# A change to a kernel

A Trainium2 kernel in raw Bass. Each change is traced through the code before it is run; then its result is given, and at the end why.

## The inputs

From the reference program:

~~~python
D_MODEL = 1024
BATCH = 1
SEQ = 1024
DEPTH = 1
DEC_BATCH = 8
DEC_SEQ = 16
PAST_LEN = 1024
CHUNK = 64
ML_HEADS = 4
ML_DH = D_MODEL // ML_HEADS
ML_W = ML_HEADS * ML_DH
CONV_CH = D_MODEL
CONV_W = 31
CONV_BUF = CONV_W - 1
XA_HEADS = 4
XA_DH = D_MODEL // XA_HEADS
XA_W = XA_HEADS * XA_DH
MEM_LEN = 256
N_BRANCH = 3
BRANCH_W = 1024
D_FF = -(-8 * D_MODEL // (3 * 256)) * 256
IN_SIZES = (ML_W, ML_W, ML_W, ML_W, ML_HEADS, ML_HEADS, 2 * CONV_CH, XA_W, N_BRANCH * D_MODEL)
N_IN = sum(IN_SIZES)
IN_SPLITS = tuple(int(s) for s in np.cumsum(IN_SIZES)[:-1])
RMS_EPS = 1e-6
LN_EPS = 1e-5
kernel_name = "hybrid_mlstm_conformer_memxattn_stream_step"
_drawn_inputs = setup_inputs
def setup_inputs(seed: int = 0) -> dict:
    key = jax.random.key(seed)
    ks = jax.random.split(key, 32)
    nrm = lambda k, shape, s: jax.random.normal(k, shape, jnp.float32) * s
    gain = lambda k, shape: 1.0 + 0.05 * jax.random.normal(k, shape, jnp.float32)
    f_bias = jnp.linspace(3.0, 6.0, ML_HEADS, dtype=jnp.float32)[None, :] + nrm(ks[0], (DEPTH, ML_HEADS), 0.1)
    i_bias = nrm(ks[1], (DEPTH, ML_HEADS), 0.1)
    return {
        "x_prompt": nrm(ks[2], (BATCH, SEQ, D_MODEL), 1.0),
        "x_sample": nrm(ks[3], (DEC_BATCH, DEC_SEQ, D_MODEL), 1.0),
        "mem_prompt": nrm(ks[4], (BATCH, MEM_LEN, D_MODEL), 1.0),
        "state_mlstm_c": nrm(ks[5], (DEPTH, DEC_BATCH, ML_HEADS, ML_DH, ML_DH), ML_DH ** -0.5),
        "state_mlstm_n": nrm(ks[6], (DEPTH, DEC_BATCH, ML_HEADS, ML_DH), 0.1),
        "state_mlstm_m": nrm(ks[7], (DEPTH, DEC_BATCH, ML_HEADS), 0.5),
        "state_conv": nrm(ks[8], (DEPTH, DEC_BATCH, CONV_BUF, CONV_CH), 0.5),
        "cache_mem_k": nrm(ks[9], (DEPTH, DEC_BATCH, MEM_LEN, XA_HEADS, XA_DH), 1.0),
        "cache_mem_v": nrm(ks[10], (DEPTH, DEC_BATCH, MEM_LEN, XA_HEADS, XA_DH), 1.0),
        "norm_mix_pre": gain(ks[11], (DEPTH, D_MODEL)),
        "norm_mix_post": gain(ks[12], (DEPTH, D_MODEL)),
        "norm_ffn_pre": gain(ks[13], (DEPTH, D_MODEL)),
        "norm_ffn_post": gain(ks[14], (DEPTH, D_MODEL)),
        "w_in": nrm(ks[15], (DEPTH, D_MODEL, N_IN), D_MODEL ** -0.5),
        "b_gate": jnp.concatenate([i_bias, f_bias], axis=-1),
        "mlstm_head_norm": gain(ks[16], (DEPTH, ML_W)),
        "conv_w": nrm(ks[17], (DEPTH, CONV_W, CONV_CH), CONV_W ** -0.5),
        "conv_b": nrm(ks[18], (DEPTH, CONV_CH), 0.02),
        "conv_ln_g": gain(ks[19], (DEPTH, CONV_CH)),
        "conv_ln_b": nrm(ks[20], (DEPTH, CONV_CH), 0.02),
        "mem_norm": gain(ks[21], (DEPTH, D_MODEL)),
        "w_mem_kv": nrm(ks[22], (DEPTH, D_MODEL, 2 * XA_W), D_MODEL ** -0.5),
        "w_branch": nrm(ks[23], (DEPTH, N_BRANCH, BRANCH_W, D_MODEL), BRANCH_W ** -0.5),
        "w_out": nrm(ks[24], (DEPTH, D_MODEL, D_MODEL), D_MODEL ** -0.5),
        "w_ffn_in": nrm(ks[25], (DEPTH, D_MODEL, 2 * D_FF), D_MODEL ** -0.5),
        "w_ffn_out": nrm(ks[26], (DEPTH, D_FF, D_MODEL), D_FF ** -0.5),
    }
def setup_inputs(seed=0):
    import zlib
    import numpy as np
    out = dict(_drawn_inputs(seed))
    spreads = {}
    factors = {'conv_ln_b': 4.655}
    for name, (base, spread) in spreads.items():
        noise = np.random.default_rng([zlib.crc32(name.encode()), seed]).standard_normal(out[name].shape)
        drawn = base * np.exp(spread * noise) if base else spread * noise
        out[name] = __import__('jax').numpy.asarray(drawn.astype(out[name].dtype))
    for name, factor in factors.items():
        out[name] = (out[name] * factor).astype(out[name].dtype)
    return out
~~~

## The kernel

This version passes the check below. Parts that the changes do not touch are left out, as marked.

~~~python
from contextlib import ExitStack
import concourse.bass as bass
from concourse import mybir
F32 = mybir.dt.float32
F32R = mybir.dt.float32r
ACT = mybir.ActivationFunctionType
ALU = mybir.AluOpType
AX_X = mybir.AxisListType.X
P = 128
D = 1024
KT = D // P
SEQ = 1024
NB, TS = 8, 16
NTOK = SEQ + NB * TS
NT = NTOK // P
NPT = SEQ // P
TC = NTOK // 3
H, DH = 4, 256
# ... lines 19 to 38 left out
class Steps:
    def __init__(self, eng, sem):
        self.eng, self.sem, self.base, self.n = eng, sem, 0, 0
    def mark(self, ins):
        ins.then_inc(self.sem, 1)
        self.n += 1
    def wait(self, back=0):
        self.eng.wait_ge(self.sem, self.base + self.n - back)
# ... lines 47 to 56 left out
def hybrid_step(nc, a, o):
    ctx = ExitStack()
    with ctx:
        def sb(name, shape, dt=F32, scope=ctx):
            return scope.enter_context(nc.sbuf_tensor(name, shape, dt))
        def sem(name):
            return ctx.enter_context(nc.semaphore(name))
# ... lines 64 to 66 left out
        ident = sb("ident", [P, P])
# ... lines 68 to 87 left out
        x_in = sb("x_in", [P, 2, D], F32, s_norm)
        sq = sb("sq", [P, D], F32, s_norm)
        x_s = sb("x_s", [P, 2, D], F32, s_norm)
# ... lines 91 to 96 left out
        hist_in = stage[0:4 * CB, :, 0:D]
# ... lines 98 to 126 left out
        q_in, k_in = sb("q_in", [P, 2, KT, P], F32, s_ml), sb("k_in", [P, 2, KT, P], F32, s_ml)
        v_in, o_in = sb("v_in", [P, KT, P], F32, s_ml), sb("o_in", [P, KT, P], F32, s_ml)
        v1 = sb("v1", [P, H, E1], F32, s_ml)
        oy = sb("oy", [P, 2, H, DH], F32, s_ml)
        kw = sb("kw", [P, H, DH], F32, s_ml)
        decay = sb("decay", [P, H, P], F32, s_ml)
        sT = sb("sT", [P, H, P], F32, s_ml)
        num = sb("num", [P, H, E1], F32, s_ml)
        C_T = sb("C_T", [P, H, 2, E1], F32, s_ml)
        y_T = sb("y_T", [P, 2, 4, P], F32, s_ml)
        den, rden, ssq, hr0, hr, hs = (sb(n, [P, H], F32, s_ml) for n in ("den", "rden", "ssq", "hr0", "hr", "hs"))
        qm = sb("qm", [P, 2, NB * (P + TS)], F32, s_ml)
        Cb_T = sb("Cb_T", [P, 2, 2, E1], F32, s_ml)
        v_own = sb("v_own", [P, 2, DH], F32, s_ml)
        n_in = y_T[0:NB * H, 0, 0:2].rearrange("p k c -> p (k c)")
        n_T = sb("n_T", [P, 2, NB * H], F32, s_ml)
        n_cols = sb("n_cols", [P, KT], F32, s_ml)
        n_row = o_in[0:KT, 0]
        keep8 = sb("keep8", [NB, H], F32, s_ml)
        s_ml.close()
        s_ff = ExitStack()
        m_hi, m_lo = sb("m_hi", [P, KT, TC], F32R, s_ff), sb("m_lo", [P, KT, TC], F32R, s_ff)
        mix_in = sb("mix_in", [P, KT, TC], F32, s_ff)
        x2 = sb("x2", [P, 3, D], F32, s_ff)
        nat = sb("nat", [P, 3, D], F32, s_ff)
        post = sb("post", [P, 2, D], F32, s_ff)
        ff_tmp = sb("ff_tmp", [P, 4, TC], F32, s_ff)
        n_ss, n_v, n_r = (sb(n, [P, 9], F32, s_ff) for n in ("n_ss", "n_v", "n_r"))
        oT, th = ff_tmp[:, 0:2], ff_tmp[:, 2:4]
        n_junk = ff_tmp[:].rearrange("p a n -> p (a n)")[:, 0:D]
        nT = u_tail[:].rearrange("p k n -> p (k n)")[:, 0:D].rearrange("p (n k c) -> p n k c", n=2, k=4)
        s_ff.close()
        s_xa = ExitStack()
        xq_in = sb("xq_in", [P, 2, KT, P], F32, s_xa)
        mk_T, mv = sb("mk_T", [P, KT, MEM], F32, s_xa), sb("mv", [P, 2, D], F32, s_xa)
# ... lines 162 to 169 stand in the diff
        gate_in = sb("gate_in", [P, 2, NTOK], F32, s_br)
        part_out = sb("part_out", [P, 2, NTOK], F32, s_br)
        s_ln = ExitStack()
        cT = sb("cT", [P, KT, NTOK], F32, s_ln)
        ln_x = sb("ln_x", [P, KT, TC], F32, s_ln)
        ln_r = sb("ln_r", [P, TC], F32, s_ln)
        s_ln.close()
        prev_in = sb("prev_in", [P, 2, NTOK], F32, s_br)
        s_br.close()
        proj_d = nc.dram_tensor("proj_d", (NPROJ, P, NTOK), F32, kind="Internal").ap()
        conv_d = nc.dram_tensor("conv_d", (KT, P, NTOK), F32, kind="Internal").ap()
        kvT_d = nc.dram_tensor("kvT_d", (2 * KT, P, MEM), F32, kind="Internal").ap()
        part_d = nc.dram_tensor("part_d", (KT, P, NTOK), F32, kind="Internal").ap()
        early_sems = ExitStack()
        early = []
        def early_sem(name):
            early.append(early_sems.enter_context(nc.semaphore(name)))
            return early[-1]
        def clear_early(eng):
            eng.sem_clear(range(min(x.num for x in early), max(x.num for x in early) + 1))
        w_loaded = [sem(f"w_loaded{s}") for s in range(RAW)]
        w_hi_done, w_lo_done, w_used = sem("w_hi_done"), sem("w_lo_done"), sem("w_used")
        phase_done = sem("phase_done")
        act_steps, dve_steps, pool_steps = sem("act_steps"), sem("dve_steps"), sem("pool_steps")
        st = {}
        w_in_v = a["w_in"][0].rearrange("(k p) c -> p k c", p=P)
        w_kv_v = a["w_mem_kv"][0].rearrange("(k p) c -> p k c", p=P)
        w_br_v = a["w_branch"][0].rearrange("b (k p) c -> b p k c", p=P)
        w_out_v = a["w_out"][0].rearrange("(k p) c -> p k c", p=P)
        w_fi_v = a["w_ffn_in"][0].rearrange("(k p) c -> p k c", p=P)
        w_fo_v = a["w_ffn_out"][0].rearrange("(z k p) c -> z p k c", p=P, k=FK)
        def load_w(sp, u, s, src, kt=KT):
            if not isinstance(u, int) or u >= RAW:
                sp.wait_ge(w_lo_done, u - RAW + 1)
# ... lines 204 to 226 left out
        wif_lo_done = sem("wif_lo_done")
        vec_loaded, tap_loaded, hist_loaded, wif_loaded = (early_sem(n) for n in ("vec_loaded", "tap_loaded", "hist_loaded", "wif_loaded"))
        consts_ready, vec_T, vec_copied, hist_Tr = (early_sem(n) for n in ("consts_ready", "vec_T", "vec_copied", "hist_Tr"))
        wif_zero, wif_hi_done = sem("wif_zero"), sem("wif_hi_done")
# ... lines 231 to 260 left out
        def pool_norm(pool):
# ... lines 262 to 266 left out
            for t, v in ((ident[:], 0.0), (sel[:], 0.0), (later[:], 0.0), (own[:], 1.0), (minus_half[:], -0.5), (ln_eps[:], LN_EPS)):
                steps.mark(nc.gpsimd.memset(t, v))
            steps.wait()
            steps.mark(nc.gpsimd.affine_select(out=ident[:], in_=ident[:], compare_op=ALU.not_equal, fill=1.0, base=0,
# ... lines 271 to 345 left out
        def pe_norm(pe):
            pe.wait_ge(consts_ready, 1)
            pe.wait_ge(vec_loaded, 7 * 16)
            nc.tensor.transpose(PS[:, 5, 0:7 * KT], vec_in[:], ident[0:7 * KT, 0:7 * KT])
            pe.wait_ge(tap_loaded, 16)
            for g in range(2):
                last = nc.tensor.transpose(PS[:, 5, 64 + 124 * g:188 + 124 * g], tap_in[:, g], ident[0:124, 0:124])
            last.then_inc(vec_T, 1)
            pe.wait_ge(hist_loaded, 16)
            for n, bank in enumerate((6, 7, 4, 5)):
                if bank == 5:
                    pe.wait_ge(vec_copied, 1)
                for q in range(4):
                    k = 4 * (n % 2) + q
                    last = nc.tensor.transpose(PS[:, bank, 120 * q:120 * (q + 1)], hist_in[:, n // 2, k * P:(k + 1) * P], ident[0:120, 0:120])
                last.then_inc(hist_Tr, 1)
            def turn(t, b):
                pe.wait_ge(x_scaled, t + 1)
                for h in range(2):
                    if not isinstance(t, int) or t > 1:
                        pe.wait_ge(x_gained, 2 * (t - 2) + h + 1)
                    for q in range(4):
                        last = nc.tensor.transpose(PS[:, 2 * b + h, P * q:P * (q + 1)], x_s[:, b, P * (4 * h + q):P * (4 * h + q + 1)], ident[:])
# ... lines 369 to 376 left out
        def dve_norm(dve):
            steps = st["dve"] = Steps(dve, dve_steps)
            steps.mark(nc.vector.memset(mean_mat[:], 1.0 / D))
# ... lines 380 to 390 left out
            def scale(t, b):
                dve.wait_ge(x_sq, t + 1)
                nc.vector.tensor_scalar(x_r0[:, b:b + 1], x_ss[:, b:b + 1], 1.0 / D, RMS_EPS, ALU.mult, ALU.add).then_inc(x_var, 1)
# ... lines 394 to 461 left out
        def pe_memkv(pe):
            def turn(j, b):
# ... lines 464 to 466 left out
                for z in range(2):
                    last = nc.tensor.transpose(PS[:, 2 + b, P * z:P * (z + 1)], kv_T[:, b, P * z:P * (z + 1)], ident[:])
# ... lines 469 to 484 left out
        state_m_loaded, wif_used, gate_read = sem("state_m_loaded"), sem("wif_used"), sem("gate_read")
        g_dve, g_act, gate_turned, gates_done, m_stored = sem("g_dve"), sem("g_act"), sem("gate_turned"), sem("gates_done"), sem("m_stored")
        p_copied = sem("p_copied")
        stage_stored = [sem("stage_stored0"), sem("stage_stored1")]
        glu_loaded, c_stored = [sem("glu_loaded0"), sem("glu_loaded1")], [sem("c_stored0"), sem("c_stored1")]
        conv_done = sem("conv_done")
        cT_loaded, tail_turned, tail_read, tail_stored, hist_moved = sem("cT_loaded"), sem("tail_turned"), sem("tail_read"), sem("tail_stored"), sem("hist_moved")
        ln_mean, ln_centred, ln_sq, ln_var, ln_std, ln_scaled, ln_z, ln_tanh, ln_y, ln_hi, ln_lo = (
            sem(n) for n in ("ln_mean", "ln_centred", "ln_sq", "ln_var", "ln_std", "ln_scaled", "ln_z", "ln_tanh", "ln_y", "ln_hi", "ln_lo"))
        tail_p, tail_s = part_out[0:CB, 0, 0:D], part_out[:, 1, 0:D]
# ... lines 495 to 630 left out
        def pe_proj(pe):
# ... lines 632 to 648 left out
            for n in range(2):
                for q in range(4):
                    t = 4 * n + q
                    last = nc.tensor.transpose(PS[:, 6 + n, P * q:P * (q + 1)], g_rows[:, P * t:P * (t + 1)], ident[:])
                last.then_inc(gate_turned, 1)
            pe.wait_ge(gate_read, 2)
            nc.tensor.transpose(PS[:, 6, 0:P], g_rows[:, P * NPT:NTOK], ident[:])
# ... lines 656 to 661 left out
            for g in range(2):
                for h in range(2):
                    if g:
                        pe.wait_ge(tail_read, h + 1)
                    for q in range(4):
                        k = 4 * h + q
                        out = PS[0:CB, 6 + h, P * q:P * (q + 1)] if g == 0 else PS[:, 6 + h, P * q:P * (q + 1)]
                        last = nc.tensor.transpose(out, u_tail[:, k, 0:CB] if g == 0 else u_tail[:, k, CB:CB + P], ident[:])
# ... lines 670 to 800 left out
        gate_loaded, part_stored = [sem("gate_loaded0"), sem("gate_loaded1")], [sem("part_stored0"), sem("part_stored1")]
        part_done, part_mul = sem("part_done"), sem("part_mul")
        prev_loaded = [sem("prev_loaded0"), sem("prev_loaded1")]
# ... lines 804 to 831 left out
                    split_hi(act, U_BR + KT * n + RAW * i + s + SPLIT, U_BR // RAW + 2 * n + i + (s + SPLIT) // RAW, (s + SPLIT) % RAW)
        def pool_branch(pool, n):
            with pool.Fori(0, 2) as i:
                for s in range(RAW):
                    split_lo(pool, U_BR + KT * n + RAW * i + s + SPLIT, (s + SPLIT) % RAW)
        def pe_branch(pe, n, ready, count):
            pe.wait_ge(ready, count)
            def body(i):
                for s in range(RAW):
                    J = KT * n + RAW * i + s
                    if not isinstance(J, int) or J > 1:
                        pe.wait_ge(part_done, J - 1)
                    use_unit(pe, U_BR + J, s, banks(s % 2), a_hi, a_lo)
            br_laps(pe, n, body)
        def dve_branch(dve, n):
            def body(i):
                for s in range(RAW):
                    J = KT * n + RAW * i + s
                    lap = 2 * n + i
                    dve.wait_ge(w_used, U_BR + J + 1)
                    dve.wait_ge(gate_loaded[s % 2], 16 * (2 * lap + s // 2 + 1))
                    if not isinstance(J, int) or J > 1:
                        dve.wait_ge(part_stored[s % 2], 16 * (2 * lap + s // 2))
                    nc.vector.scalar_tensor_tensor(out=thirds(part_out[:, s % 2]), in0=thirds(gate_in[:, s % 2]), scalar=1.0,
                                                   in1=PS[:, 3 * (s % 2):3 * (s % 2) + 3, 0:TC], op0=ALU.add,
                                                   op1=ALU.mult).then_inc(part_mul if n else part_done, 1)
                    if n:
                        dve.wait_ge(part_mul, J - KT + 1)
                        dve.wait_ge(prev_loaded[s % 2], 16 * (2 * (lap - 2) + s // 2 + 1))
                        nc.vector.tensor_tensor(part_out[:, s % 2], part_out[:, s % 2], prev_in[:, s % 2], ALU.add).then_inc(part_done, 1)
            br_laps(dve, n, body)
        qk_loaded, vo_loaded = [sem("qk_loaded0"), sem("qk_loaded1")], sem("vo_loaded")
        (ml_M, ml_S, ml_turn, ml_D, ml_exp, ml_v1, ml_kw, ml_o, ml_sT, ml_intra, ml_U, ml_inter, ml_num, ml_rden, ml_sq,
         ml_var, ml_pow, ml_y, ml_upd, ml_state, ml_yT, ml_gain, ml_hi, ml_lo, ml_init) = (
# ... lines 866 to 878 stand in the diff
        def ml_tiles(eng, chunk, steps=None, per=0):
            chunk(0, 0, 0)
            with eng.Fori(0, (NPT - 2) // 2) as i:
                if steps:
                    steps.enter(i, 2 * per)
                chunk(2 * i + 1, 1, i)
                chunk(2 * i + 2, 0, i + 1)
            if steps:
                steps.leave((NPT - 2) // 2)
            chunk(NPT - 1, 1, (NPT - 1) // 2)
        def sp_mlstm(sp):
            def tiles(first, t):
                return proj_d[first:first + KT, :, tok(t)].rearrange("k p n -> p k n")
            def load(t, b):
                if not isinstance(t, int) or t > 0:
                    sp.wait_ge(ml_turn, 3 * t)
                sp.dma_start(v_in[:], tiles(VV, t)).then_inc(vo_loaded, 16)
                sp.dma_start(o_in[:], tiles(OO, t)).then_inc(vo_loaded, 16)
                if not isinstance(t, int) or t > 1:
                    sp.wait_ge(ml_inter, H * (t - 1))
                sp.dma_start(q_in[:, b], tiles(QQ, t)).then_inc(qk_loaded[b], 16)
                sp.dma_start(k_in[:, b], tiles(KK, t)).then_inc(qk_loaded[b], 16)
            sp.dma_start(n_in, a["state_mlstm_n"][0].rearrange("b h d -> (b h) d")).then_inc(n_loaded, 16)
            load(0, 0)
            load(1, 1)
            with sp.Fori(0, (NPT - 2) // 2) as i:
                load(2 * i + 2, 0)
                load(2 * i + 3, 1)
            load(SB, 0)
            sp.wait_ge(ml_turn, 3 * (SB + 1))
            sp.dma_start(nb_in, a["state_mlstm_n"][0]).then_inc(n_loaded, 16)
            sp.wait_ge(ml_inter, H * NPT)
# ... lines 911 to 926 stand in the diff
            sp.wait_ge(nu_new, 1)
            sp.dma_start(o["s_n"][0], nb_in).then_inc(fin_stored, 16)
            sp.wait_ge(nf_copied, 3)
            sp.dma_start(o["p_n"][0, 0].rearrange("h (z p) -> (h z) p", z=2), n_row).then_inc(fin_stored, 16)
            for h in range(H):
                sp.wait_ge(fc_copied, h + 1)
                sp.dma_start(c_dram(o["p_c"], 0, h), fc_out(h)).then_inc(fin_stored, 16)
            sp.wait_ge(fin_stored, 16 * (2 + H))
            for b in range(2):
                sp.wait_ge(cb_stored[b], 16 * NB * H // 2 + 16)
        def fc_out(h):
            return (q_in if h < 2 else k_in)[:, 0].rearrange("p (n z a) c -> p n z (a c)", n=2, z=2)[:, h % 2]
        def pe_mlstm(pe):
            def scores(t, b, uses):
                first = isinstance(t, int) and t == 0
                def state_read(banks):
                    if not first:
                        pe.wait_ge(ml_state, KT * (t - 1) + banks)
                state_read(2)
                for h in range(H):
                    last = nc.tensor.matmul(PS[:, 1, P * h:P * (h + 1)], sel[:, h], M_rows[:, tok(t)], start=True, stop=True)
                last.then_inc(ml_M, 1)
                pe.wait_ge(qk_loaded[b], 32 * (uses + 1))
                for h in range(H):
                    for z in range(2):
                        last = nc.tensor.matmul(PS[:, 0, P * h:P * (h + 1)], k_in[:, b, 2 * h + z], q_in[:, b, 2 * h + z],
                                                start=z == 0, stop=z == 1)
                last.then_inc(ml_S, 1)
                pe.wait_ge(vo_loaded, 32 * (t + 1))
                for n, src in enumerate((v_in, o_in, k_in[:, b])):
                    state_read(4 + 2 * n)
                    for k in range(KT):
                        last = nc.tensor.transpose(PS[:, 2 + 2 * n + k // 4, P * (k % 4):P * (k % 4 + 1)], src[:, k], ident[:])
                    last.then_inc(ml_turn, 1)
                pe.wait_ge(ml_v1, t + 1)
                if not first:
                    y_turn(t - 1, 1 - b)
                pe.wait_ge(ml_sT, t + 1)
                for h in range(H):
                    if h == 2 and not first:
                        pe.wait_ge(ml_gain, 2 * t)
                    nc.tensor.matmul(PS[:, h, 0:E1], sT[:, h], v1[:, h], start=True, stop=True).then_inc(ml_intra, 1)
            def y_turn(t, b):
                pe.wait_ge(ml_y, t + 1)
                for n in range(2):
                    for q in range(4):
                        k = 4 * n + q
                        last = nc.tensor.transpose(PS[:, 2 + n, P * q:P * (q + 1)], oy[:, b, k // 2, P * (k % 2):P * (k % 2 + 1)], ident[:])
                    last.then_inc(ml_yT, 1)
            def chunk(t, b, uses):
                scores(t, b, uses)
                pe.wait_ge(ml_o, t + 1)
                pe.wait_ge(ml_kw, t + 1)
                if isinstance(t, int) and t == 0:
                    pe.wait_ge(ml_init, 1)
                for h in range(H):
                    for z in range(2):
                        last = nc.tensor.matmul(PS[:, 4 + h, 0:E1], q_in[:, b, 2 * h + z], C_T[:, h, z], start=z == 0, stop=z == 1)
                    last.then_inc(ml_inter, 1)
                for h in range(H):
                    if h < 2:
                        pe.wait_ge(ml_U, H * t + 2 * (h + 1))
                    else:
                        pe.wait_ge(ml_num, H * t + 2 * (h - 1))
                    for z in range(2):
                        nc.tensor.matmul(PS[:, 2 * h + z, 0:E1], kw[:, h, P * z:P * (z + 1)], v1[:, h], start=True, stop=True).then_inc(ml_upd, 1)
            pe.wait_ge(n_loaded, 16)
            for z in range(2):
                last = nc.tensor.transpose(PS[:, 2, 32 * z:32 * (z + 1)], n_in[:, P * z:P * (z + 1)], ident[0:32, 0:32])
            nc.tensor.transpose(PS[0:NB, 2, 64:64 + H], keep_r[:, NPT:NSEG], ident[0:H, 0:H]).then_inc(nf_turn, 1)
            pe.wait_ge(nf_copied, 1)
            ml_tiles(pe, chunk)
            scores(SB, 0, SB // 2)
            pe.wait_ge(ml_o, SB + 1)
            pe.wait_ge(ml_kw, SB + 1)
            pe.wait_ge(ml_U, H * (SB + 1))
            with pe.Fori(0, H) as h:
# ... lines 1004 to 1015 stand in the diff
                    r = NB * h + b
                    if b < NB - 1:
                        state_turn(b + 1)
                    pe.wait_ge(sc_own, r + 1)
                    if b > 1:
                        pe.wait_ge(sc_new, r - 1)
                    for z in range(2):
                        last = nc.tensor.matmul(PS[:, 2 + b % 2, DH * z:DH * (z + 1)], v_own[:, b % 2, P * z:P * (z + 1)],
                                                kw[:, bass.ds(h, 1)].rearrange("p h d -> p (h d)"), start=True, stop=True)
                    last.then_inc(sc_upd, 1)
                    pe.wait_ge(sc_CT, r + 3)
                    for z in range(2):
                        last = nc.tensor.matmul(PS[:, 4, 0:E1], qm[:, z, P * b:P * (b + 1)], Cb_T[:, b % 2, z],
                                                start=b == 0 and z == 0, stop=b == NB - 1 and z == 1)
                last.then_inc(ml_inter, 1)
            for h in range(H):
                last = nc.tensor.matmul(PS[0:NB, 6 + h // 2, DH * (h % 2):DH * (h % 2 + 1)], own[:], kw[:, h], start=True, stop=True)
            last.then_inc(nu_done, 1)
            pe.wait_ge(nf_copied, 2)
            nc.tensor.transpose(PS[0:KT, 5, 0:P], n_cols[:], ident[:]).then_inc(nf_turn, 1)
            def final_state(h):
                if h > 1:
                    pe.wait_ge(fc_copied, h - 1)
                for ze in range(2):
                    for zd in range(2):
                        last = nc.tensor.transpose(PS[:, h % 2, DH * ze + P * zd:DH * ze + P * (zd + 1)],
                                                   C_T[:, h, zd, P * ze:P * (ze + 1)], ident[:])
                last.then_inc(fc_turn, 1)
            final_state(0)
            final_state(1)
            y_turn(SB, 0)
            final_state(2)
            final_state(3)
# ... lines 1049 to 1105 left out
        def keep_col(h, s):
            if isinstance(s, int) and isinstance(h, int):
                return keep_b[:, h, s:s + 1]
            if isinstance(h, int):
                return keep_b[:, h, bass.ds(s, 1)]
            return keep_b[:, bass.ds(h, 1), s:s + 1].rearrange("p h s -> p (h s)")
# ... lines 1112 to 1124 left out
        def dve_mlstm(dve):
# ... lines 1126 to 1166 left out
            def chunk(t, b, uses):
# ... lines 1168 to 1171 left out
                for h in range(H):
                    for z in range(2):
                        dve.wait_ge(ml_upd, KT * t + 2 * h + z + 1)
                        nc.vector.scalar_tensor_tensor(out=C_T[:, h, z], in0=C_T[:, h, z], scalar=keep_col(h, t), in1=PS[:, 2 * h + z, 0:E1],
                                                       op0=ALU.mult, op1=ALU.add).then_inc(ml_state, 1)
                rows(t, b)
            steps.mark(nc.vector.memset(C_T[:], 0.0))
            steps.mark(nc.vector.memset(v1[:, :, DH:E1], 1.0))
            steps.link(nc.vector.memset(qm[:], 0.0))
            dve.sem_inc(ml_init, 1)
            dve.wait_ge(nf_turn, 1)
            steps.mark(nc.vector.tensor_copy(n_T[:].rearrange("p z n -> p (z n)"), PS[:, 2, 0:2 * NB * H]))
            nc.vector.tensor_copy(keep8[:], PS[0:NB, 2, 64:64 + H]).then_inc(nf_copied, 1)
            ml_tiles(dve, chunk, steps, 3)
            dve.wait_ge(ml_state, KT * NPT)
            nc.vector.tensor_copy(n_cols[:].rearrange("p (h z) -> p h z", h=H), C_T[:, :, :, DH]).then_inc(nf_copied, 1)
            front(SB, 0, 1)
            dve.sem_inc(sc_CT, 2)
            for b in range(2):
                dve.sem_inc(cb_stored[b], 16)
            with dve.Fori(0, H) as h:
                for z in range(2):
                    last = nc.vector.tensor_copy(qm[:, z].rearrange("p (b r) -> p b r", b=NB)[:, :, 0:TS],
                                                 q_in[:, 0, bass.ds(2 * h + z, 1)].rearrange("p k (b r) -> p (k b) r", b=NB))
                last.then_inc(sc_qm, 1)
                for b in range(NB):
                    r = NB * h + b
                    if b > 1:
                        dve.wait_ge(sc_upd, r - 1)
                    nc.vector.tensor_scalar(v_own[:, b % 2], v1[:, bass.ds(h, 1), 0:DH].rearrange("p h d -> p (h d)"), own[:, b:b + 1], None,
                                            ALU.mult).then_inc(sc_own, 1)
                    if b:
                        new_state(dve, h, b - 1)
                new_state(dve, h, NB - 1)
                inter(SB, h, 4, H * SB + h + 1)
            dve.wait_ge(nu_done, 1)
            dve.wait_ge(n_loaded, 32)
            for h in range(H):
                last = nc.vector.scalar_tensor_tensor(out=nb_in[:, h], in0=nb_in[:, h], scalar=keep8[:, h:h + 1],
                                                      in1=PS[0:NB, 6 + h // 2, DH * (h % 2):DH * (h % 2 + 1)], op0=ALU.mult, op1=ALU.add)
            last.then_inc(nu_new, 1)
            dve.wait_ge(nf_turn, 2)
            nc.vector.tensor_copy(n_row, PS[0:KT, 5, 0:P]).then_inc(nf_copied, 1)
            denominators(SB)
            rows(SB, 0)
            gain(SB)
        def new_state(dve, h, b):
# ... lines 1219 to 1230 stand in the diff
            sp.dma_start(mk_T[:], kvT_d[0:KT].rearrange("k p m -> p k m")).then_inc(mkv_loaded, 16)
            sp.dma_start(mv[:], o["p_mem_v"][0, 0].rearrange("(z m) h d -> m z (h d)", m=P)).then_inc(mkv_loaded, 16)
            def load(t, b):
                if not isinstance(t, int) or t > 1:
                    sp.wait_ge(xa_S, t - 1)
                sp.dma_start(xq_in[:, b], proj_d[XQ:XQ + KT, :, tok(t)].rearrange("k p n -> p k n")).then_inc(xq_loaded[b], 16)
            def cache(name, b, slot):
                v = a[name][0].rearrange("b (z m) h d -> b m z (h d)", m=P)
                v = v[b] if isinstance(b, int) else v[bass.ds(b, 1)].rearrange("b m z c -> (b m) z c")
                sp.dma_start(cache_in[:, slot], v).then_inc(cache_loaded[slot], 16)
            load(0, 0)
            load(1, 1)
            with sp.Fori(1, NPT // 2) as i:
# ... lines 1244 to 1262 stand in the diff
                if not isinstance(t, int) or t > 1:
                    pe.wait_ge(xa_exp, t - 1)
                for h in range(H):
                    for z in range(2):
                        last = nc.tensor.matmul(PS[:, 2 * b + h // 2, MEM * (h % 2):MEM * (h % 2 + 1)], xq_in[:, b, 2 * h + z],
                                                mk_T[:, 2 * h + z], start=z == 0, stop=z == 1)
                last.then_inc(xa_S, 1)
            def p_turn(t, b):
                pe.wait_ge(xa_p, t + 1)
                if not isinstance(t, int) or t > 0:
                    pe.wait_ge(xa_copied, t)
                for m in range(2):
                    for h in range(H):
                        last = nc.tensor.transpose(PS[:, 4 + m, P * h:P * (h + 1)], prob[:, b, h, P * m:P * (m + 1)], ident[:])
                last.then_inc(xa_pT, 1)
            def out(t, b):
                pe.wait_ge(xa_copied, t + 1)
                if not isinstance(t, int) or t > 0:
                    pe.wait_ge(xa_half, 2 * t)
                for k in range(KT):
                    for m in range(2):
                        last = nc.tensor.matmul(PS[:, 6 + k // 4, P * (k % 4):P * (k % 4 + 1)], mv[:, m, P * k:P * (k + 1)],
                                                prob_T[:, b, m, k // 2], start=m == 0, stop=m == 1)
                last.then_inc(xa_y, 1)
            pe.wait_ge(mkv_loaded, 32)
            scores(0, 0, 0)
            scores(1, 1, 0)
            p_turn(0, 0)
            scores(2, 0, 1)
            p_turn(1, 1)
            out(0, 0)
            scores(3, 1, 1)
            p_turn(2, 0)
            out(1, 1)
            with pe.Fori(2, NPT // 2) as i:
                for b in range(2):
                    t = 2 * i + b
                    scores(t, b, i)
                    p_turn(t - 1, 1 - b)
                    out(t - 2, b)
            p_turn(NPT - 1, 1)
            out(NPT - 2, 0)
            out(NPT - 1, 1)
            pe.wait_ge(xa_half, 2 * NPT)
            pe.wait_ge(xa_exp, NPT)
            def k_turn(b, s, lap):
                pe.wait_ge(cache_loaded[s], 16 * (lap + 1))
                for g in range(2):
                    if not isinstance(b, int) or b > 0:
                        pe.wait_ge((ck_a, ck_d)[g], b)
                    for q in range(4):
                        k = 4 * g + q
                        for m in range(2):
                            last = nc.tensor.transpose(PS[:, 4 + k // 2, MEM * (k % 2) + P * m:MEM * (k % 2) + P * (m + 1)],
                                                       cache_in[:, s, m, P * k:P * (k + 1)], ident[:])
                    last.then_inc(ck_turn, 1)
            def k_scores(b, s, first=False, end=False):
                pe.wait_ge(ck_a, b + 1)
                pe.wait_ge(ck_d, b + 1)
                pe.wait_ge(ck_q, b + 1)
                for k in range(KT):
                    h = k // 2
                    last = nc.tensor.matmul(PS[:, h // 2, MEM * (h % 2):MEM * (h % 2 + 1)], xqm[:, s, k], ck_T[s][:, k],
# ... lines 1326 to 1345 stand in the diff
                                                    prob_T[:, 0, m, k // 2, bass.ds(TS * b, TS)], start=m == 0, stop=m == 1)
                    last.then_inc(cv_used, 1)
        def act_xattn(act):
            def probs(t, b, ready):
                act.wait_ge(xa_max, t + 1)
                if not isinstance(t, int) or t > 1:
                    act.wait_ge(xa_pT, t - 1)
                for h in range(H):
                    last = nc.scalar.activation(prob[:, b, h], PS[:, 2 * b + h // 2, MEM * (h % 2):MEM * (h % 2 + 1)], ACT.Exp,
                                                bias=smax[:, b, h:h + 1], accum_out=ssum[:, b, h:h + 1])
                last.then_inc(xa_exp, 1)
            def turned(t, b):
                act.wait_ge(xa_pT, t + 1)
                if not isinstance(t, int) or t > 1:
                    act.wait_ge(xa_y, t - 1)
                nc.scalar.copy(prob_T[:, b].rearrange("p m h j -> p m (h j)"), PS[:, 4:6]).then_inc(xa_copied, 1)
            def hi(t):
                for n in range(2):
                    act.wait_ge(xa_half, 2 * t + n + 1)
                    act.wait_ge(gates_done, 1)
                    nc.scalar.copy(A_hi[:, 4 * n:4 * n + 4, tok(t)], xa_T[:, n]).then_inc(xa_hi, 1)
            probs(0, 0, 0)
            probs(1, 1, 0)
            turned(0, 0)
            for t in (2, 3):
                probs(t, t % 2, 0)
                turned(t - 1, 1 - t % 2)
                hi(t - 2)
            with act.Fori(2, NPT // 2) as i:
                for b in range(2):
                    t = 2 * i + b
                    probs(t, b, 0)
                    turned(t - 1, 1 - b)
                    hi(t - 2)
# ... lines 1380 to 1382 left out
            def keys(b, s):
                act.wait_ge(ck_turn, 2 * b + 1)
# ... lines 1385 to 1406 left out
        def dve_xattn(dve):
# ... lines 1408 to 1442 left out
            def own_queries(b, s):
                if not isinstance(b, int) or b > 1:
                    dve.wait_ge(ck_used, b - 1)
                steps.link(nc.vector.memset(xqm[:, s], 0.0))
                c = slice(TS * b, TS * (b + 1)) if isinstance(b, int) else bass.ds(TS * b, TS)
                nc.vector.tensor_copy(xqm[:, s, :, c], xq_in[:, 0, :, c]).then_inc(ck_q, 1)
            def keys(b, s):
                dve.wait_ge(ck_turn, 2 * b + 2)
# ... lines 1451 to 1463 left out
            half(SB, cv_used, NB)
        early_sems.close()
        x2_loaded, post_loaded, mix_loaded, y_stored = sem("x2_loaded"), sem("post_loaded"), [sem(f"mix_loaded{r}") for r in range(4)], sem("y_stored")
        mix_hi, mix_lo = sem("mix_hi"), sem("mix_lo")
        f_copied, f_turned, f_nat = sem("f_copied"), sem("f_turned"), sem("f_nat")
        n_sq, n_var, n_pow, n_post, n_x2, n_xs, n_turned, n_gain, n_hi, n_lo, n_y = (
            sem(n) for n in ("n_sq", "n_var", "n_pow", "n_post", "n_x2", "n_xs", "n_turned", "n_gain", "n_hi", "n_lo", "n_y"))
        f_th, f_v, f_g, f_hi, f_lo = sem("f_th"), sem("f_v"), sem("f_g"), sem("f_hi"), sem("f_lo")
# ... lines 1472 to 1530 left out
        def pe_ffn(pe):
            def turn(third, c, b):
# ... lines 1533 to 1535 left out
                for n in range(3):
                    last = nc.tensor.transpose(PS[:, 6 + b, P * n:P * (n + 1)], oT[:, b, P * n:P * (n + 1)], ident[:])
                last.then_inc(f_turned, 1)
            def third_of(third, last):
# ... lines 1540 to 1546 left out
                for n in range(3):
                    pe.wait_ge(n_xs, 3 * third + n + 1)
                    for h in range(2):
                        if n == 2:
                            pe.wait_ge(n_gain, HALVES * third + h + 1)
                        for q in range(4):
                            k = 4 * h + q
                            t = nc.tensor.transpose(PS[:, 2 * (n % 2) + h, P * q:P * (q + 1)], nat[:, n, P * k:P * (k + 1)], ident[:])
# ... lines 1555 to 1562 left out
                def out_lap(i, first):
                    for s in range(RAW):
# ... lines 1565 to 1569 left out
                        if z and not (first and s == 1):
# ... lines 1571 to 1576 left out
        def act_ffn(act):
# ... lines 1578 to 1596 left out
            def third_of(third, last):
# ... lines 1598 to 1612 left out
                def in_lap(i, first, end):
                    for s in range(RAW):
# ... lines 1615 to 1619 left out
                        if s % 2 == 0:
                            gate(third, p, s // 2)
                            if not (first and s == 0):
# ... lines 1623 to 1649 left out
        def pool_ffn(pool):
# ... lines 1651 to 1661 left out
            def third_of(third, last):
# ... lines 1663 to 1671 left out
                def in_lap(i, first, end):
                    for s in range(RAW):
                        split_lo(pool, unit(third, KT + SPLIT + s) + RAW * i, (s + SPLIT) % RAW, FK if end and s > 1 else KT)
                        if s % 2 == 0 and not (first and s == 0):
# ... lines 1676 to 1695 left out
        def dve_ffn(dve):
# ... lines 1697 to 1702 left out
            def variance(third, n):
                dve.wait_ge(n_sq, NORMS * third + n + 2)
                nc.vector.tensor_scalar(n_v[:, n:n + 1], n_ss[:, n:n + 1], 1.0 / D, RMS_EPS, ALU.mult, ALU.add).then_inc(n_var, 1)
# ... lines 1706 to 1849 left out
_INS = ["x_prompt", "x_sample", "mem_prompt", "state_mlstm_c", "state_mlstm_n", "state_mlstm_m", "state_conv",
        "cache_mem_k", "cache_mem_v", "norm_mix_pre", "norm_mix_post", "norm_ffn_pre", "norm_ffn_post", "w_in",
        "b_gate", "mlstm_head_norm", "conv_w", "conv_b", "conv_ln_g", "conv_ln_b", "mem_norm", "w_mem_kv",
        "w_branch", "w_out", "w_ffn_in", "w_ffn_out"]
_OUTS = [("y_prompt", (1, SEQ, D)), ("y_sample", (NB, TS, D)), ("p_c", (1, 1, H, DH, DH)), ("p_n", (1, 1, H, DH)),
         ("p_m", (1, 1, H)), ("p_conv", (1, 1, CB, D)), ("p_mem_k", (1, 1, MEM, H, DH)),
         ("p_mem_v", (1, 1, MEM, H, DH)), ("s_c", (1, NB, H, DH, DH)), ("s_n", (1, NB, H, DH)), ("s_m", (1, NB, H)),
         ("s_conv", (1, NB, CB, D))]
# ... lines 1858 to 1872 left out
~~~

## The check

Each version is built for the chip and then run in the instruction-level simulator with its race detector on. The run must end, and the outputs must be finite and agree with the reference within bounds. A version can fail by a data race, a semaphore race, a deadlock, NaN or inf, wrong values, a read of memory that it has not written, or a refusal by the build. The simulator fills memory that was never written with NaN and refuses most reads of bytes that still belong to an earlier tile.

## Change 1, to the kernel above

~~~diff
--- before.py
+++ after.py
@@ -162,8 +162,8 @@
         prob = sb("prob", [P, 2, H, MEM], F32, s_xa)
         prob_T = sb("prob_T", [P, 2, 2, H, P], F32, s_xa)
         xa_T = sb("xa_T", [P, 2, 4, P], F32, s_xa)
-        cache_in = sb("cache_in", [P, 2, 2, D], F32, s_xa)
-        xqm = sb("xqm", [P, 2, KT, P], F32, s_xa)
+        cache_in = sb("cache_in", [P, 4, 2, D], F32, s_xa)
+        xqm = prob_T[:].rearrange("p b m h j -> p b (m h) j")
         smax, ssum, rsum = (sb(n, [P, 2, H], F32, s_xa) for n in ("smax", "ssum", "rsum"))
         s_xa.close()
         s_br = ExitStack()
@@ -866,13 +866,14 @@
             sem(n) for n in ("ml_M", "ml_S", "ml_turn", "ml_D", "ml_exp", "ml_v1", "ml_kw", "ml_o", "ml_sT", "ml_intra", "ml_U",
                              "ml_inter", "ml_num", "ml_rden", "ml_sq", "ml_var", "ml_pow", "ml_y", "ml_upd", "ml_state",
                              "ml_yT", "ml_gain", "ml_hi", "ml_lo", "ml_init"))
-        n_loaded, cb_loaded, cb_stored = sem("n_loaded"), [sem("cb_loaded0"), sem("cb_loaded1")], [sem("cb_stored0"), sem("cb_stored1")]
+        n_loaded, cb_loaded, cb_stored = sem("n_loaded"), [sem(f"cb_loaded{s}") for s in range(4)], [sem("cb_stored0"), sem("cb_stored1")]
         sc_T, sc_CT, sc_own, sc_upd, sc_new, sc_qm, sc_n, fin_stored = (
             sem(n) for n in ("sc_T", "sc_CT", "sc_own", "sc_upd", "sc_new", "sc_qm", "sc_n", "fin_stored"))
         nf_turn, nf_copied, nu_done, nu_new, fc_turn, fc_copied = (
             sem(n) for n in ("nf_turn", "nf_copied", "nu_done", "nu_new", "fc_turn", "fc_copied"))
         SB = NPT
-        cb_in, cb_new = q_in[:, 1].rearrange("p (n z a) c -> p n z (a c)", n=2, z=2), k_in[:, 1].rearrange("p (n z a) c -> p n z (a c)", n=2, z=2)
+        cb_in = [x.rearrange("p (n z a) c -> p n z (a c)", n=2, z=2)[:, n] for x in (q_in[:, 1], o_in) for n in range(2)]
+        cb_new = k_in[:, 1].rearrange("p (n z a) c -> p n z (a c)", n=2, z=2)
         nb_in = v_in[0:NB].rearrange("p k c -> p (k c)").rearrange("p (h d) -> p h d", h=H)
         def tok(t):
             return slice(P * t, P * (t + 1)) if isinstance(t, int) else bass.ds(P * t, P)
@@ -911,16 +912,16 @@
             def c_dram(t, b, h):
                 v = t[0, b].rearrange("h (z e) d -> h e z d", z=2)
                 return v[h] if isinstance(h, int) else v[bass.ds(h, 1)].rearrange("h e z d -> (h e) z d")
-            for b in range(2):
-                sp.dma_start(cb_in[:, b], c_dram(a["state_mlstm_c"], b, 0)).then_inc(cb_loaded[b], 16)
+            for b in range(4):
+                sp.dma_start(cb_in[b], c_dram(a["state_mlstm_c"], b, 0)).then_inc(cb_loaded[b], 16)
             def head(h, last):
                 for b in range(NB):
                     sp.wait_ge(sc_new, NB * h + b + 1)
                     sp.dma_start(c_dram(o["s_c"], b, h), cb_new[:, b % 2]).then_inc(cb_stored[b % 2], 16)
-                    if b < NB - 2:
-                        sp.dma_start(cb_in[:, b % 2], c_dram(a["state_mlstm_c"], b + 2, h)).then_inc(cb_loaded[b % 2], 16)
+                    if b < NB - 4:
+                        sp.dma_start(cb_in[b % 4], c_dram(a["state_mlstm_c"], b + 4, h)).then_inc(cb_loaded[b % 4], 16)
                     elif not last:
-                        sp.dma_start(cb_in[:, b % 2], c_dram(a["state_mlstm_c"], b + 2 - NB, h + 1)).then_inc(cb_loaded[b % 2], 16)
+                        sp.dma_start(cb_in[b % 4], c_dram(a["state_mlstm_c"], b + 4 - NB, h + 1)).then_inc(cb_loaded[b % 4], 16)
             with sp.Fori(0, H - 1) as h:
                 head(h, False)
             head(H - 1, True)
@@ -1004,12 +1005,12 @@
                 pe.wait_ge(ml_num, H * SB + h)
                 pe.wait_ge(sc_qm, h + 1)
                 def state_turn(b):
-                    pe.wait_ge(cb_loaded[b % 2], 16 * (NB // 2 * h + b // 2 + 1))
+                    pe.wait_ge(cb_loaded[b % 4], 16 * (NB // 4 * h + b // 4 + 1))
                     pe.wait_ge(sc_CT, NB * h + b + 1)
                     for ze in range(2):
                         for zd in range(2):
                             last = nc.tensor.transpose(PS[:, b % 2, DH * zd + P * ze:DH * zd + P * (ze + 1)],
-                                                       cb_in[:, b % 2, ze, P * zd:P * (zd + 1)], ident[:])
+                                                       cb_in[b % 4][:, ze, P * zd:P * (zd + 1)], ident[:])
                     last.then_inc(sc_T, 1)
                 state_turn(0)
                 for b in range(NB):
@@ -1219,12 +1220,12 @@
             r = NB * h + b
             dve.wait_ge(sc_upd, r + 1)
             dve.wait_ge(cb_stored[b % 2], 16 * (NB // 2 * h + b // 2 + 1))
-            nc.vector.scalar_tensor_tensor(out=cb_new[:, b % 2], in0=cb_in[:, b % 2], scalar=keep_col(h, NPT + b),
+            nc.vector.scalar_tensor_tensor(out=cb_new[:, b % 2], in0=cb_in[b % 4], scalar=keep_col(h, NPT + b),
                                            in1=PS[:, 2 + b % 2].rearrange("p (z d) -> p z d", z=2), op0=ALU.mult, op1=ALU.add).then_inc(sc_new, 1)
         xq_loaded, mkv_loaded = [sem("xq_loaded0"), sem("xq_loaded1")], sem("mkv_loaded")
         (xa_S, xa_max, xa_exp, xa_p, xa_pT, xa_copied, xa_y, xa_half, xa_hi, xa_lo) = (
             sem(n) for n in ("xa_S", "xa_max", "xa_exp", "xa_p", "xa_pT", "xa_copied", "xa_y", "xa_half", "xa_hi", "xa_lo"))
-        cache_loaded = [sem("cache_loaded0"), sem("cache_loaded1")]
+        cache_loaded = [sem(f"cache_loaded{s}") for s in range(4)]
         ck_turn, ck_a, ck_d, ck_q, ck_used, cv_used = (sem(n) for n in ("ck_turn", "ck_a", "ck_d", "ck_q", "ck_used", "cv_used"))
         ck_T = (mk_T, mv[:].rearrange("p z c -> p (z c)").rearrange("p (k m) -> p k m", k=KT))
         def sp_xattn(sp):
@@ -1244,19 +1245,19 @@
                 load(2 * i, 0)
                 load(2 * i + 1, 1)
             load(SB, 0)
-            for b in range(2):
+            for b in range(4):
                 cache("cache_mem_k", b, b)
-            with sp.Fori(1, NB // 2) as i:
-                for b in range(2):
-                    sp.wait_ge(ck_turn, 2 * (2 * i + b - 1))
-                    cache("cache_mem_k", 2 * i + b, b)
-            for b in range(2):
-                sp.wait_ge(ck_turn, 2 * (NB - 1 + b))
+            with sp.Fori(1, NB // 4) as i:
+                for s in range(4):
+                    sp.wait_ge(ck_turn, 2 * (4 * i + s - 3))
+                    cache("cache_mem_k", 4 * i + s, s)
+            for b in range(4):
+                sp.wait_ge(ck_turn, 2 * (NB - 3 + b))
                 cache("cache_mem_v", b, b)
-            with sp.Fori(1, NB // 2) as i:
-                for b in range(2):
-                    sp.wait_ge(cv_used, 2 * i + b - 1)
-                    cache("cache_mem_v", 2 * i + b, b)
+            with sp.Fori(1, NB // 4) as i:
+                for s in range(4):
+                    sp.wait_ge(cv_used, 4 * i + s - 3)
+                    cache("cache_mem_v", 4 * i + s, s)
         def pe_xattn(pe):
             def scores(t, b, lap):
                 pe.wait_ge(xq_loaded[b], 16 * (lap + 1))
@@ -1326,20 +1327,21 @@
                                             start=first and k % 4 == 0, stop=end and k % 4 == 3, skip_group_check=True)
                 last.then_inc(ck_used, 1)
             k_turn(0, 0, 0)
-            k_turn(1, 1, 0)
-            k_scores(0, 0, first=True)
-            with pe.Fori(1, NB // 2) as i:
-                for s in range(2):
-                    b = 2 * i + s
+            for b in range(1, 4):
+                k_turn(b, b, 0)
+                k_scores(b - 1, 1 - b % 2, first=b == 1)
+            with pe.Fori(1, NB // 4) as i:
+                for s in range(4):
+                    b = 4 * i + s
                     k_turn(b, s, i)
-                    k_scores(b - 1, 1 - s)
+                    k_scores(b - 1, 1 - s % 2)
             k_scores(NB - 1, 1, end=True)
             p_turn(SB, 0)
             pe.wait_ge(xa_copied, SB + 1)
-            with pe.Fori(0, NB // 2) as i:
-                for s in range(2):
-                    b = 2 * i + s
-                    pe.wait_ge(cache_loaded[s], 16 * (NB // 2 + i + 1))
+            with pe.Fori(0, NB // 4) as i:
+                for s in range(4):
+                    b = 4 * i + s
+                    pe.wait_ge(cache_loaded[s], 16 * (NB // 4 + i + 1))
                     for k in range(KT):
                         for m in range(2):
                             last = nc.tensor.matmul(PS[:, 6 + k // 4, bass.ds(P * (k % 4) + TS * b, TS)], cache_in[:, s, m, P * k:P * (k + 1)],
~~~

### Trace

1. The hunks, in order.
- Allocation: `cache_in` goes from 2 to 4 slots. `xqm` becomes a view of `prob_T`.
- mLSTM names: `cb_loaded` becomes 4 semaphores. `cb_in` becomes four [P,2,256] views, two in `q_in[:, 1]` and two in `o_in`. `cb_new` keeps its bytes.
- `sp_mlstm`: four first loads, then a reload four states ahead.
- `pe_mlstm`: `state_turn` waits on and reads slot `b % 4`.
- `new_state` reads `cb_in[b % 4]`. `cache_loaded` becomes 4 semaphores.
- `sp_xattn`: K and V loads run four deep, with new `ck_turn` and `cv_used` thresholds.
- `pe_xattn`: the key prologue, key loop and value loop run by four.

2. Space. `cache_in` grows by 2·2·1024·4 = 16384 bytes and the old `xqm` (2·8·128·4 = 8192) leaves. The `s_xa` scope is then 8192·5 + 4096 + 32768 + 96 = 77920 bytes. Taking E1 as 257, `s_ml` is 16384 + 8192 + 4112 + 8192 + 8192 + 4112 + 8224 + 4096 + 96 + 9216 + 4112 + 2048 + 304 = 77280. The scopes overlay each other, so against `s_ml` the peak rises by about 640 bytes before padding. The allocations outside the scopes are partly left out, so the total cannot be formed.

3. Semaphores: four more. The Trainium skill's overview gives 256 per NeuronCore. The printed names come to roughly 160, and the early ones are released by `early_sems.close()`. Several definitions are left out, so an exact count is not available. `clear_early` clears only the span between early numbers, and the printed early ones are created well before the new names.

4. `cb_in` views. `q_in[:, 1]` and `o_in` are both [P,8,128]. With n=2, z=2, a=2 each gives [P,2,2,256], and `[:, n]` gives [P,2,256], which matches `c_dram`'s "h e z d" of [128,2,256]. The view of `o_in` is taken without `[:]`, unlike most of the printed code. Is `rearrange` available there? The printed lines do not decide it, so a small build risk stays.

5. Is `o_in` free when slots 2 and 3 are loaded? Its last input is loaded by `load(SB, 0)`, and PE transposes it in `scores(SB, 0, ...)`. SP executes `sp.wait_ge(ml_turn, 3 * (SB + 1))` = 27 before the loads, and the transposes of v, o and k for SB carry the 25th to 27th increments. The gate values are later taken from PSUM copies, so no printed reader of `o_in` remains. `q_in[:, 1]` is covered by `ml_inter >= 32`.

6. Does `n_row = o_in[0:KT, 0]` collide with slot 2? DVE writes it after `dve.wait_ge(nf_turn, 2)`, which follows every `new_state` on DVE. PE issues that `nf_turn` after all state transposes, and matmuls complete in program order. The last load into slot 2 is state 6 of head 3, which PE waited for. The final head loads nothing for b ≥ 4. Every access is ordered before the copy.

7. Counts for `cb_loaded[s]`. Each head adds two loads per slot. Head 0, b=0 waits 16; b=4 waits 32; head 1, b=0 waits 16·(2+0+1) = 48; head 3, b=7 waits 16·(6+1+1) = 128. Eight loads per slot total 128. The reload of slot b%4 follows `sc_new >= NB*h+b+1`, so the DVE read is complete. PE's transpose of that state precedes its `sc_upd`, which `new_state` waited for. For b ≥ 4 the source is b−4 of head h+1, whose slot is b%4. A second load into a slot cannot overlap the first, because a consumed use lies between them.

8. Does DVE see the loaded bytes in `new_state`? It waits `sc_upd >= r+1`. PE issued that update after `state_turn(b)`, which waited on `cb_loaded[b % 4]`. The chain holds for slots 2 and 3 as well. `cb_new` stays two deep under the unchanged `cb_stored` wait.

9. K loads. Slots 0 to 3 take b=0..3. With `Fori(1, 2)` there is one trip: b=4 waits `ck_turn >= 2`, b=7 waits 8. `k_turn` adds two per b, so 2(b−3) means that `k_turn(b-4)` is complete. V slot 0 waits 2·5 = 10, which is `k_turn(4)`; slot 3 waits 16, which is `k_turn(7)`. Later V loads wait `cv_used` 1 to 4, the end of the matmuls on b=0..3.

10. PE key side. The prologue runs turn 0, turn 1, scores(0, slot 0), turn 2, scores(1, slot 1), turn 3, scores(2, slot 0). The loop has b=4 with scores(3, slot 1), up to b=7 with scores(6, slot 0), then scores(7, slot 1). The slots equal b%2, as ACT's and DVE's two-slot key and query buffers need. `first` is true only for score 0 and `end` only for 7, so the accumulation flags are as before. Loads: b<4 wait 16, b≥4 wait 32; V waits 16·3, then 16·4. The issue order of turns and scores equals the old one, so no cycle appears.

11. `xqm` over `prob_T`: the merge (m h) gives [P,2,8,128], the old shape, and the memset writes a whole slot before PE reads it. Can `own_queries(0, 0)` overwrite `prob_T[:, 0]` while `out(NPT - 2, 0)` reads it, or `own_queries(1, 1)` while `out(NPT - 1, 1)` reads slot 1? `own_queries` itself has no wait for b ≤ 1. PE waits `xa_half >= 2 * NPT` before the keys, so DVE must produce `half(7)`, which needs the end of `out(7)`, before its `keys(0, 0)`. Whether `own_queries` stands after `half(7)` lies in lines left out (1451 to 1463). The function's natural order, prompt tiles first, would close it, but this is not shown.

12. Correction of scope for step 11: the other end must be checked too. ACT rewrites `prob_T[:, 0]` in `turned(SB, 0)` after `act.wait_ge(xa_pT, t + 1)`. PE increments that in `p_turn(SB, 0)`, issued after `k_scores(NB - 1, 1, end=True)`, and completion on PE is in order. The last `xqm` reads are therefore over, and DVE's last `xqm` write was already met through `ck_q`. The value loop reads after `xa_copied >= SB + 1`. This end is closed.

13. Phase overlay. `xq_in` to `xa_T` keep their offsets; only `cache_in`'s tail and the small statistics move. New slots 2 and 3 cover about 60 to 76 KiB of the shared region, formerly mLSTM buffers. Their loads come after the whole prompt stream in `sp_xattn`, on the same SP queue behind waits on `xa_S`, which cross-attention compute must produce. The mLSTM accesses are long past by then.

14. Weighing. All slot arithmetic and semaphore totals agree, and no cycle was found. The riskiest new access is the `xqm` memset over `prob_T`; its start rests on `half(7)` coming first on DVE, which `pe.wait_ge(xa_half, 2 * NPT)` makes likely without proving it, and its end is closed by `act.wait_ge(xa_pT, t + 1)`. Smaller risks are the space total and the bare `o_in.rearrange`. The forecast is a pass, with a data race on `prob_T` as the main alternative.

Verdict before the run: it passes the check (chance of passing: 77 in 100).

### Result

The version failed with a data race.

~~~text
RaceCondition: Single-core race (core 0)
WRITE(o_in) without proper synchronization with prior op READ(o_in) which is DVE instruction #960, but this WRITE is only synchronized with DVE instructions through #959.
Prior Instruction I-6764 : DVE TensorScalarPtr out=[dt.float32@k_in_set+1024:[[2048, 128], [1, 512]]] in=[dt.float32@o_in_set:[[1024, 128], [1, 512]], dt.float32@keep_b_set:R[DVE_tmp_6769][[64, 128], [1, 1]], dt.float32@PS_set+1024:[[4096, 128], [1, 512]]] op0=AluOpType.mult reverse0=False op1=AluOpType.add reverse1=False apply_transpose=False is_tensor_scalar_addr=False is_scalar_tensor_tensor=True is_tensor_tensor_scan=False negate_second_output=False  update:S[sc_new]++1
Current Instruction I-6804 : DVE TensorCopy wait:S[nf_turn]>=2 out=[dt.float32@o_in_set:[[1024, 8], [1, 128]]] in=[dt.float32@PS_set+2560:[[4096, 8], [1, 128]]]  update:S[nf_copied]++1
~~~

## Trying a fix

The message sets the current write, the DVE copy into `n_row` (`o_in[0:KT, 0]`), against read #960, `new_state` on `o_in` at offset 0: slot 2, state 6 of head 3. The write is synchronized only through #959, by the code order likely `v_own` for state 7, which PE met through `sc_own`. DVE queue order is not completion. The copy's `nf_turn >= 2` comes from PE, whose last `sc_new` wait is r - 1 = 30, covering state 5 only; `new_state(dve, h, 6)` is the 31st increment. SP waits for 32, but DVE waits on nothing after that. Moving slot 2 into `o_in` set this off; step 6 took DVE program order for completion. A repair must wait for `sc_new` before the copy. Slot 3 lies outside `n_row`; no other printed slip appears.

~~~diff
--- before.py
+++ after.py
@@ -1213,4 +1213,5 @@
             last.then_inc(nu_new, 1)
             dve.wait_ge(nf_turn, 2)
+            dve.wait_ge(sc_new, NB * H)
             nc.vector.tensor_copy(n_row, PS[0:KT, 5, 0:P]).then_inc(nf_copied, 1)
             denominators(SB)
~~~

The wait for `NB * H` = 32 covers every `new_state`, so the read of slot 2 is complete before `n_row` is written. All 32 increments come from earlier DVE instructions whose own waits do not depend on this copy, so no deadlock arises and no space or semaphore is added. The remaining risk is a later fault hidden so far, chiefly `xqm` over `prob_T`, where the place of `own_queries` after `half` rests on left-out lines. Chance of passing: 80 in 100.

The patched version passed the check.

The patched version passes (not run on a chip), so the wait cures the fault for the check. The count 32 is one more than the pair needs: 31 covers state 6. "Covering state 5 only" should read as only up to state 5 of head 3: 30 covers r = 0 to 29. "A repair must wait for `sc_new` before the copy" is too strong: `n_row` could instead lie in bytes that no slot of `cb_in` uses. The wait could also stand on PE, for 31 before its second `nf_turn`. All four slots stay.

## Why change 1 failed

The rule behind the message: a DVE write over bytes that an earlier DVE instruction read needs a semaphore path or an explicit drain between them, and queue order does not count. Before the change `cb_in` lay in `q_in[:, 1]`, away from `n_row`.

On a chip, the Trainium skill's PSUM page gives VectorE a strict FIFO queue. This is a write after a read, and `new_state` for state 7 and four `nb_in` updates lie between the two.

On a chip. Only the checker objects to this; by the code and the pages no harm to the result on a chip follows (not run).

The trace in hindsight. Step 6 went wrong. It asked about exactly this collision and closed it with "which follows every `new_state` on DVE" and "Every access is ordered before the copy". That took program order on DVE as completion, and used PE's transposes, which cover PE's reads of slot 2 but not DVE's own. Following `sc_new` from the last reader to the copy would have shown the gap.

The `prob_T` suspicion of steps 11 and 14 concerns lines that the patched version keeps unchanged, and it passed, so that was no fault for the checker. The doubt in step 4 about `o_in.rearrange` is answered by the failing run, since the program was built and ran.

To carry over. When a buffer gains a new reader, take each later write to any of its aliases, also on the same engine, and count whether a path of semaphore waits before that write, direct or through another engine, covers the completion of the last reader. For this race detector, DVE queue order does not stand in for that wait.
